# A change to a kernel

A Trainium2 kernel in raw Bass. Each change is traced through the code before it is run; then its result is given, and at the end why.

## The inputs

From the reference program:

~~~python
D_MODEL = 1024
BATCH = 1
SEQ = 256
DEPTH = 2
GRID_W = 64
CTX_LEN = 256
HEAD_DIM = 64
ATTN_SCALE = HEAD_DIM ** -0.5
BLOCK = 128
N_MIX_HEADS = D_MODEL // HEAD_DIM
A_HEADS = N_MIX_HEADS // 2
A_KV_HEADS = A_HEADS // 4
A_WINDOW = 128
B_HEADS = N_MIX_HEADS - A_HEADS
NA_KH_MAX = 8
NA_KW = 16
NA_QCOLS = 16
NA_KCOLS = 32
C_HEADS = D_MODEL // (2 * HEAD_DIM)
C_VDIM = 2 * HEAD_DIM
ROPE_THETA = 10000.0
ROPE_AXIS_DIM = HEAD_DIM // 2
FF_DIM = 256 * math.ceil(8 * D_MODEL / (3 * 256))
N_EXPERTS = 8
TOP_K = 2
EXPERT_FF = 7 * D_MODEL // 2
LN_EPS = 1e-5
N_EVEN = (DEPTH + 1) // 2
N_ODD = DEPTH // 2
DN_ALPHA = (2 * DEPTH) ** 0.25
DN_BETA = (8 * DEPTH) ** -0.25
MASK_VALUE = -1e30
A_Q = A_HEADS * HEAD_DIM
A_KV = A_KV_HEADS * HEAD_DIM
B_W = B_HEADS * HEAD_DIM
AB_SPLITS = [A_Q, A_Q + A_KV, A_Q + 2 * A_KV, A_Q + 2 * A_KV + B_W, A_Q + 2 * A_KV + 2 * B_W]
AB_IN = A_Q + 2 * A_KV + 3 * B_W
AB_OUT = A_Q + B_W
C_QK = C_HEADS * 2 * HEAD_DIM
~~~

The reference program's inputs, by name, type and shape:

~~~text
x: float32 [1, 256, 1024]
c: float32 [1, 1024]
ctx: float32 [1, 256, 1024]
c_ctx: float32 [1024]
w_mod: float32 [2, 1024, 6144]
b_mod: float32 [2, 6144]
ln_g: float32 [2, 2, 1024]
ln_b: float32 [2, 2, 1024]
w_in_ab: float32 [1, 1024, 2304]
w_out_ab: float32 [1, 1024, 1024]
sink_a: float32 [1, 8]
rpb_b: float32 [1, 8, 15, 31]
w_in_c: float32 [1, 1024, 3072]
w_out_c: float32 [1, 1024, 1024]
lam_c: float32 [1, 4, 64]
subln_c: float32 [1, 128]
w_ffn_up: float32 [1, 1024, 5632]
w_ffn_down: float32 [1, 2816, 1024]
w_router: float32 [1, 1024, 8]
w_exp_up: float32 [1, 8, 1024, 7168]
w_exp_down: float32 [1, 8, 3584, 1024]
~~~

## The kernel

This version passes the check below. Parts that the changes do not touch are left out, as marked.

~~~python
import math
from contextlib import ExitStack
import numpy as np
import concourse.bass as bass
from concourse import mybir
F32 = mybir.dt.float32
F32R = mybir.dt.float32r
U32 = mybir.dt.uint32
I32 = mybir.dt.int32
ALU = mybir.AluOpType
ACT = mybir.ActivationFunctionType
AX = mybir.AxisListType
P = 128
D = 1024
KT = D // P
SEQ = 256
CTX = 256
BLK = 4
TOK = BLK * P
DEPTH = 2
HD = 64
GRID_W = 64
ROWS = SEQ // GRID_W
# ... lines 24 to 34 left out
EFF = 3584
EFT = EFF // P
# ... lines 37 to 41 left out
CW = 2048
# ... lines 43 to 46 left out
LANE = 32
RING = 4
MRING = 8
DR = 2 * ROWS - 1
DC = 2 * NKW - 1
ZL = 2 * GRID_W - 1
C_ID, C_ROT, C_MA, C_MB, C_COS, C_SIN, C_IOTA = 0, 128, 256, 768, 832, 1088, 1344
C_ALL = 1352
NS = 3
BIG = 2 * P
SMALLS = NS * LANE
PARTS = SEQ // LANE
NC = NE * PARTS
# ... lines 60 to 96 left out
def item_constants():
# ... lines 98 to 102 left out
    cm[:, M_SUM:M_SUM + LANE] = np.tile(np.eye(LANE, dtype=np.float32), (P // LANE, 1))
# ... lines 104 to 121 left out
def trunk(nc, x, ctx_in, vecs, consts, item_consts, w_mod, ln_g, ln_b, w_in_ab, w_out_ab, sink_a, rpb, w_in_c,
          w_out_c, lam_c, subln, w_up, w_down, w_router, w_eup, w_edown, out):
    ctx = ExitStack()
    with ctx:
        base = 16512
        def sb(name, shape, dt, off):
            return nc.alloc_sbuf_tensor_at(name, shape, dt, offset=base + off)
        def sem(name):
            return ctx.enter_context(nc.semaphore(name))
        K = 1024
        X = sb("X", [P, BLK, D], F32, 0)
        HH = sb("HH", [P, KT, TOK], F32R, 16 * K)
        HL = sb("HL", [P, KT, TOK], F32R, 32 * K)
        ROWS_AT = sb("ROWS_AT", [P, KT, TOK], F32, 32 * K)
        RAW = sb("RAW", [P, RING, CW], F32, 48 * K)
        WH = sb("WH", [P, 2, CW], F32R, 80 * K)
        WL = sb("WL", [P, 2, CW], F32R, 96 * K)
        CN = sb("CN", [P, C_ALL], F32, 112 * K)
        o = 112 * K + 5440
        assert 4 * C_ALL <= 5440
        ZERO = sb("ZERO", [P, 512], F32, o); o += 2048
        VT = sb("VT", [P, 160], F32, o); o += 640
        ST = sb("ST", [P, KT, LANE], F32, o); o += 1024
# ... lines 145 to 150 left out
        R0 = 125 * K
        assert o <= R0, o
        F = sb("F", [P, KT, TOK], F32, R0)
        ROWS_PRE = sb("ROWS_PRE", [P, 2, 512], F32, R0 + 58 * K)
        RAWF = sb("RAWF", [P, 2, CW], F32, R0 + 16 * K)
        QT = sb("QT", [P, 8, TOK], F32, R0)
        KTT = sb("KTT", [P, 8, TOK], F32, R0 + 16 * K)
        V0 = sb("V0", [P, BLK, 640], F32, R0 + 32 * K)
        BIAS = sb("BIAS", [P, 2, B_HEADS, SEQ], F32, R0 + 42 * K)
        V1 = sb("V1", [P, BLK, D], F32, R0 + 32 * K)
# ... lines 161 to 165 left out
        OSB = sb("OSB", [P, D], F32, R0 + 78 * K)
        OSBX = sb("OSBX", [P, D], F32, R0 + 52 * K)
# ... lines 168 to 170 left out
        GT = sb("GT", [P, FT, TOK], F32, R0)
        GH = sb("GH", [P, 2, 4, TOK], F32R, R0 + 44 * K)
        GL = sb("GL", [P, 2, 4, TOK], F32R, 16 * K)
        T = sb("T", [P, 2, 512], F32, R0 + 60 * K)
        SUMH = sb("SUMH", [P, 2, 4, CTX], F32R, R0 + 44 * K)
        SUML = sb("SUML", [P, 2, 4, CTX], F32R, R0 + 52 * K)
        DIFH = sb("DIFH", [P, 4, CTX], F32R, R0 + 64 * K)
        DIFL = sb("DIFL", [P, 4, CTX], F32R, R0 + 68 * K)
        COMB = sb("COMB", [P, 512], F32, R0 + 80 * K)
        COMC = ZERO
        GATE = sb("GATE", [P, 2, D], F32, R0 + 64 * K)
        LNR = sb("LNR", [P, 2, D], F32, R0 + 72 * K)
        TMP = sb("TMP", [P, 512], F32, R0 + 80 * K)
        WR = sb("WR", [P, KT, LANE], F32, 113 * K)
        LSUM = sb("LSUM", [P, SEQ], F32, R0 + 48 * K)
        NST = EFT // 4
# ... lines 187 to 189 left out
        WITH2 = 4
        GATHERS = (3, 4)
        order = [(who, "u", st, kq) for st in range(NST) for who, kq in up_order]
        order += [(who, "d", st, 0) for st in range(NST) for who in (0, 1, "big", 2)]
# ... lines 194 to 200 stand in the diff
        THREES = 5
        order1 = [(0, "u", st, kq) for st in range(LEAD) for kq in range(4)]
        st0, j0 = SINGLE
        order1 += [(j0, "u", st0, 0), (j0, "u", st0, 1), ("big", "u", 0, 0), (j0, "u", st0, 2), (j0, "u", st0, 3)]
        for p, ((st0, j0), (st1, j1)) in enumerate(PAIRS[:THREES]):
            for (st, j), kqs, big in (((st0, j0), (0, 1), 0), ((st0, j0), (2, 3), None), ((st1, j1), (0,), 1),
                                      ((st1, j1), (1, 2), 2), ((st1, j1), (3,), None)):
                order1 += [(j, "u", st, kq) for kq in kqs]
                if big is not None:
                    order1.append(("big", "u", *divmod(1 + 3 * p + big, 4)))
        for n, ((st0, j0), (st1, j1)) in enumerate(PAIRS[THREES:]):
            st = 4 + n
            order1 += [(j0, "u", st0, 0), ("big", "u", st, 0), (j0, "u", st0, 1), ("big", "u", st, 1),
                       (j0, "u", st0, 2), (j0, "u", st0, 3), ("big", "u", st, 2), (j1, "u", st1, 0), (j1, "u", st1, 1),
                       (j1, "u", st1, 2), ("big", "u", st, 3), (j1, "u", st1, 3)]
        assert 1 + 3 * THREES == 4 * 4 and len(PAIRS) - THREES == NST - 4
        assert sorted(map(str, order1)) == sorted(map(str, order[:len(order1)]))
        order1 += order[len(order1):]
        CPI = len(order)
        BPI = 6 * NST
# ... lines 221 to 226 stand in the diff
        FS = sb("FS", [P, KT, NS * LANE], F32, 0)
        SEL = sb("SEL", [P, 2, NS * P], F32, 3 * K)
        GA = sb("GA", [P, EFT, BIG], F32, 16 * K)
        HE = sb("HE", [P, KT, BIG], F32R, 44 * K)
        LE = sb("LE", [P, KT, BIG], F32R, 52 * K)
        TH = sb("TH", [P, 2, 4, BIG], F32R, 44 * K)
        BH = sb("BH", [P, 2, CW], F32R, 60 * K)
        RAWA = sb("RAWA", [P, 4, CW], F32, 76 * K)
        RAWAL = sb("RAWAL", [P, 4, CW], F32R, 76 * K)
        GATE3 = sb("GATE3", [P, D], F32, R0 + 32 * K)
        TMP3 = sb("TMP3", [P, 512], F32, R0 + 36 * K)
        BACK = sb("BACK", [P, NS, 2 * P], F32, 112 * K + 512)
        BACKR = sb("BACKR", [P, NS, 2 * P], F32R, 112 * K + 512)
        YG = sb("YG", [P, NS - 1, 512], F32, 0)
        YLB = sb("YLB", [P, NS, 512], F32R, 32 * K)
# ... lines 242 to 253 stand in the diff
        AF = sb("AF", [P, 2, 512], F32, o); o += 4096
        TL = sb("TL", [P, 2, 4, BIG], F32R, 52 * K)
        SSIL = sb("SSIL", [P, NS, P], F32, o); o += 4 * NS * P
        assert o <= R0 + 60 * K
# ... lines 258 to 271 stand in the diff
            return FR0[:, k, :] if k < 4 else FR1[:, k - 4, :] if k < 6 else FR2[:, k - 6, :]
        TOKEN_PARTS = (((0, FR0),), ((4, FR1), (6, FR2)))
        MX = lambda g: SM[:, (g % 2) * 8:(g % 2) * 8 + 8]
        MM = lambda g: SM[:, 16 + (g % 2) * 4:20 + (g % 2) * 4]
# ... lines 276 to 298 left out
        POS = SR[:, 144:288].rearrange("p (b c) -> p b c", b=2)
# ... lines 300 to 308 left out
        def mod_row(u):
            if u < MOD_PRE:
                return ROWS_PRE[:, u, 0:256].rearrange("p (h q) -> p h q", h=2)
            return ROWS_AT[:, 4 + u % 2 * 2:6 + u % 2 * 2, TOK - P:TOK]
# ... lines 313 to 339 left out
        for st in range(FT // 2):
# ... lines 341 to 354 left out
        C_OUT1 = len(chunks)
# ... lines 356 to 361 left out
        for part in (("mod", 0), ("mod", 1), ("mod", 2), ("weight", 0), ("mod", 3), ("weight", 1),
                     ("mod", 4), ("mod", 5), ("mod", 6), ("mod", 7)):
            loads.append(part)
            m_next += part[0] == "mod"
# ... lines 366 to 371 left out
        assert m_next == MOD_UNITS * MQ
        early = [("weight", 0), ("weight", 1)]
        pos = {key: i for i, key in enumerate(key for key in loads if key not in early)}
        def raw(kind, c):
            if (kind, c) in early:
                return RAWF[:, c, :]
            return RAW[:, pos[kind, c] % RING, :]
        def landed(kind, c):
            if (kind, c) in early:
                return s_early[c], 16
            return s_landed[pos[kind, c] % RING], 16 * (pos[kind, c] // RING + 1)
        def kview(kind, t):
            k = {"s": 8, "m": 4, "h": 2}[kind]
            return t[:, 0:CW // 2 if kind == "h" else CW].rearrange("p (k n) -> p k n", k=k)
        def width(c):
            return CW // 2 if chunks[c][0] == "h" else CW
        s_const = sem("constants_landed")
        s_x = [sem(f"x_half_landed{half}") for half in range(2)]
        s_small = sem("small_inputs_landed")
        s_wr = sem("router_weights_landed")
# ... lines 392 to 398 stand in the diff
        s_lo = sem("weights_lo_ready")
        s_khalf = sem("first_contraction_half_used")
        s_fold = sem("norm_rows_folded")
        s_vt = sem("vectors_transposed")
# ... lines 403 to 488 left out
        s_ini = sem("expert_buffers_cleared")
# ... lines 490 to 622 left out
        def rope_tiles(l, i):
            if l == 0:
                tiles = {0: [(QT, 0), (QT, 1)], 1: [(QT, 2), (QT, 3)], 2: [(KTT, 0), (KTT, 1)]}.get(i, [])
                return [(2 * i + j, *t) for j, t in enumerate(tiles)]
            if i >= 8:
                return []
            return [(N_ROPE0 + 2 * i + j, QT if i < 4 else KTT, 2 * (i % 4) + j) for j in range(2)]
        N_ROPE0, N_ROPE = 6, 6 + 16
        def projection(l):
            every, lat = slice(0, TOK), slice(CTX, TOK)
            plan = []
            if l == 0:
                for i in range(2):
                    plan.append([(every, QT[:, 2 * i + j, :]) for j in range(2)])
                plan.append([(every, "keys of A")] + [(slice(P, 2 * P), V0[:, b, 0:P]) for b in range(BLK)])
                for i in range(2):
                    plan.append([(every, QT[:, 4 + 2 * i + j, :]) for j in range(2)])
# ... lines 640 to 642 left out
            else:
                for i in range(4):
                    plan.append([(slice(0, SEQ), QT[:, 2 * i + j, lat]) for j in range(2)])
# ... lines 646 to 650 left out
            return [(c0 + i, tiles) for i, tiles in enumerate(plan)]
        used = []
        t, kh_n, y_n = 0, 0, 0
        for l in range(2):
            for c, tiles in projection(l):
                t += len(tiles)
                kh_n += not tiles
                used.append((s_qps, t) if tiles else (s_khalf, kh_n))
            for nh in range(2):
                kh_n += 1
                y_n += len(ln_blocks(2 * l))
                used += [(s_khalf, kh_n), (s_yps, y_n)]
            if l == 0:
                used += [(s_up, 2), (s_up, 4)]
                used += [(s_prod, PROD * g + n) for g in range(FT // 2 - 1) for n in (5, 7)]
                used += [(s_dn, nh * (DU + 3) + u + 1 + 3 * (u == DU - 1)) for nh, u, _, _ in units]
        assert len(used) == C_MOE and t == NT0 + NT1
        block = ctx.enter_context(nc.Block())
        def ring_of(q, i):
# ... lines 670 to 693 stand in the diff
                q, ahead = q + CPI, 0
            else:
                ahead = 1
            if q in bigs:
                return s_bused, i * BPI + ((ahead - 1) * BPI + bigs.index(q) + 1)
            return s_sused, i * SPI + (ahead * SPI + smalls.index(q) + 1)
        def big_place(a, i):
            return (big_at1 if isinstance(i, int) else big_at)[a]
        def big_turn_bank(st, s):
            return 7 if (st, s) == (NST - 1, 1) else 6
        def unit_at(st, j, i):
            if isinstance(i, int) and st < LEAD:
                return UNITS1.index((st, j))
# ... lines 707 to 709 left out
        def small_used(who, what, st, h, i):
            if isinstance(i, int):
                return s_sused, i * SPI + (SPI + small_at1.index(order1.index((who, what, st, h))) + 1)
            return s_sused, i * SPI + (SPI + small_at.index(order.index((who, what, st, h))) + 1)
        def last_load(eng):
            eng.wait_ge(s_tab, 1)
            return eng.value_load(TAB[0:1, 0:1], min_val=1, max_val=NE - 1)
        @block.sync
        def _(sp):
            sp.dma_start(VR[:, :], vecs[0:112, :]).then_inc(s_const, 16)
            sp.dma_start(VRN[:, :], vecs[112:160, :]).then_inc(s_const, 16)
            sp.dma_start(CN[:, :], consts).then_inc(s_const, 16)
            def load_tokens(half):
                cols = slice(half * 512, (half + 1) * 512)
                for b in range(2):
                    sp.dma_start(X[:, b, cols], ctx_in[0, b * P:(b + 1) * P, cols]).then_inc(s_x[half], 16)
                    sp.dma_start(X[:, 2 + b, cols], x[0, b * P:(b + 1) * P, cols]).then_inc(s_x[half], 16)
            load_tokens(0)
            def load_mod(m):
                sp.dma_start(raw("mod", m), w_mod[m // MQ, m % MQ]).then_inc(landed("mod", m)[0], 16)
            order_of = {v: k for k, v in pos.items()}
            for what, c in loads:
                if (what, c) not in early and pos[what, c] >= RING:
                    before, cb = order_of[pos[what, c] - RING]
                    sp.wait_ge(s_lo if before == "weight" else s_modused, cb + 1)
                if what == "mod":
                    load_mod(c)
                else:
                    kind, src = chunks[c]
                    sp.dma_start(kview(kind, raw(what, c)), src).then_inc(landed(what, c)[0], 16)
                if (what, c) == ("weight", 1):
                    load_tokens(1)
# ... lines 742 to 748 stand in the diff
                    who, what, st, h = (order1 if isinstance(i, int) else order)[q]
                    if (what == "d") != (phase == "down"):
                        continue
                    if who not in e:
                        n = 3 if who == "big" else who
                        e[who] = sp.value_load(TAB[0:1, bass.ds(i + (TE + n * NI), 1)], min_val=0, max_val=NE - 1)
                    if not isinstance(i, int) or ring_of(q, i) >= MRING:
                        sp.wait_ge(*chunk_used(ring_before(q, i), i))
                    if what == "d":
                        src = w_edown[bass.ds(e[who], 1), h, st]
# ... lines 759 to 783 stand in the diff
                load_experts(i + 1, "up")
            load_experts(last_i, "down")
            sp.wait_ge(*chunk_used(2 - MRING, last_i + 1))
            sp.dma_start(LNR3[:, 0, :], ln_g[1, 1].partition_broadcast(P)).then_inc(s_lnr3, 16)
            sp.dma_start(LNR3[:, 1, :], ln_b[1, 1].partition_broadcast(P)).then_inc(s_lnr3, 16)
            for n, (b, half) in enumerate(((2, 0), (2, 1), (3, 0), (3, 1))):
                cols = slice(half * 512, (half + 1) * 512)
                sp.wait_ge(s_fin, n + 1)
                sp.dma_start(out[0, (b - 2) * P:(b - 1) * P, cols], X[:, b, cols]).then_inc(s_out, 16)
            sp.wait_ge(s_out, 64)
        @block.gpsimd
        def _(gp):
            gp.memset(ZP[:, :], 0.0).then_inc(s_zp, 1)
            gp.memset(ZERO[:, :], 0.0).then_inc(s_zero, 1)
            gp.memset(ST[:, :, 2:LANE], 0.0).then_inc(s_stz, 1)
            gp.dma_start(SINK[:, :], sink_a[0].partition_broadcast(P)).then_inc(s_small, 16)
            gp.dma_start(LAMP[:, :], lam_c[0].rearrange("a b -> (a b)").partition_broadcast(P)).then_inc(s_small, 16)
            gp.dma_start(SUBC[:, :], subln[0].rearrange("(p o) -> p o", o=1)).then_inc(s_small, 16)
            gp.wait_ge(s_zp, 1)
            for h in range(B_HEADS):
                gp.dma_start(ZP[h * DR:(h + 1) * DR, GRID_W - NKW:GRID_W - NKW + DC],
                             rpb[0, h, KH_MAX - ROWS:KH_MAX - ROWS + DR]).then_inc(s_zpl, 16)
            gp.wait_ge(s_zpl, 16 * B_HEADS)
            gp.wait_ge(s_modused, MQ * MOD_PRE)
            rows = ZP[:, 0:ZL]
            gp.dma_start(fbias, rows.unsqueeze(1).to_broadcast([B_HEADS * DR, GRID_W, ZL])).then_inc(s_fb, 16)
            gp.wait_ge(s_fb, 16)
            fb = fbias.rearrange("(h r) c z -> r h (c z)", h=B_HEADS)
            for r in range(ROWS):
                for kr in range(ROWS):
                    src = fb[kr - r + ROWS - 1][:, GRID_W - 1:GRID_W - 1 + GRID_W * (ZL - 1)]
                    src = src.rearrange("h (c y) -> c h y", y=ZL - 1)[:, :, 0:GRID_W]
                    p0 = (r % 2) * GRID_W
                    gp.dma_start(BIAS[p0:p0 + GRID_W, r // 2, :, kr * GRID_W:(kr + 1) * GRID_W], src)\
                        .then_inc(s_bl, 16)
            for p in range(3):
                if p % 2 == 0:
                    gp.wait_ge(s_otr, 16 if p == 0 else 20)
                else:
                    gp.wait_ge(s_ln, ln_before[p])
                gp.dma_start(LNR[:, 0, :], ln_g[p // 2, p % 2].partition_broadcast(P)).then_inc(s_lnr, 16)
                gp.dma_start(LNR[:, 1, :], ln_b[p // 2, p % 2].partition_broadcast(P)).then_inc(s_lnr, 16)
                if p == 2:
                    gp.dma_start(CM[:, :], item_consts).then_inc(s_cm, 16)
                    gp.memset(WR[:, :, :], 0.0).then_inc(s_wz, 1)
                    gp.wait_ge(s_wz, 1)
                    gp.dma_start(WR[:, :, 0:NE], w_router[0].rearrange("(k p) e -> p k e", p=P)).then_inc(s_wr, 16)
            gp.wait_ge(s_lnr, 96)
            gp.wait_ge(s_xh, ln_before[2] + 2)
# ... lines 833 to 840 stand in the diff
            def mm3(ps, ah, al, bh, bl, start, stop):
                mm(ps, ah, bh, start=start, stop=False)
                mm(ps, ah, bl, start=False, stop=False)
                return mm(ps, al, bh, start=False, stop=stop)
# ... lines 845 to 850 left out
            def mod_columns(u):
                pe.wait_ge(s_modrow, u + 1)
                bank, at = column_place(u)
                for h in range(2):
                    last = nc.tensor.transpose(PS[:, bank, at + h * P:at + (h + 1) * P], mod_row(u)[:, h, :], ident)
                last.then_inc(s_modcol, 1)
            def mod_chunk(m):
                u, q = divmod(m, MQ)
                bank, at = mod_place(u)
# ... lines 860 to 863 left out
                for k in range(2):
                    for j in range(4):
                        last = mm(PS[j * LANE:(j + 1) * LANE, bank, at:at + 256], ST[:, 2 * q + k, :], w[:, k, j, :],
# ... lines 867 to 925 left out
            def h_halves():
                for n, b in enumerate(ln_blocks(0)):
# ... lines 928 to 938 left out
                    for dt in range(KT):
                        bank, at = half_place(1, turn, dt)
# ... lines 941 to 944 left out
            def turn_latents(n):
# ... lines 946 to 950 left out
                for dt in range(KT):
                    bank, at = half_place(2, 0, dt)
# ... lines 953 to 956 left out
            def turn_context(part):
# ... lines 958 to 962 left out
                for dt in range(4 * part, 4 * part + 4):
                    bank, at = half_place(2, 1, dt)
# ... lines 965 to 1075 left out
            def attention0():
# ... lines 1077 to 1079 left out
                def scores(gi, b, g, units):
                    nk = n_keys(0, b)
                    for j in units:
# ... lines 1083 to 1085 left out
                        qt, half, kt = head_of(0, g, j)
# ... lines 1087 to 1136 left out
            def attention1():
                pe.wait_ge(s_qdr, NT0 + NT1)
                pe.wait_ge(s_rope, N_ROPE)
                def scores(i):
                    gi, (b, g) = NG0 + i, groups[1][i]
                    for j in range(4):
                        if i >= 1:
                            pe.wait_ge(s_exp, 4 * (gi - 1) + j + 1)
                        qt, half, kt = head_of(1, g, j)
# ... lines 1146 to 1350 left out
            def gather_small(dt):
                n = (NS - 1) * LANE
                for b in range(2):
                    last = mm(PS[:, 6, dt * n:(dt + 1) * n], X[:, 2 + b, dt * P:(dt + 1) * P],
                              SEL[:, b, LANE:SMALLS], start=(b == 0), stop=(b == 1))
                if dt == KT - 1:
                    last.then_inc(s_gat, 2)
            def gather(half):
                for dt in range(4 * half, 4 * half + 4):
                    at = dt % 4 * SMALLS
                    for b in range(2):
                        last = mm(PS[:, 2 + half, at:at + SMALLS], X[:, 2 + b, dt * P:(dt + 1) * P],
                                  SEL[:, b, 0:SMALLS], start=(b == 0), stop=(b == 1))
                last.then_inc(s_gat, 1)
            def scatter_split(bank, b, j, start, last_half=False):
                lo = YLB[:, j, :] if last_half else YLO[:, j, :] if j < 2 else YLX[:, :]
                at = BACKR[:, j, b * P:(b + 1) * P]
                mm(PS[:, bank, :], at, YSH[:, j, :], start=start, stop=False)
                return mm(PS[:, bank, :], at, lo, start=False, stop=(j == NS - 1))
# ... lines 1370 to 1380 left out
            def experts():
                def phases(i):
                    first = isinstance(i, int)
                    def big_up(st, kq):
                        a = 4 * st + kq
                        if st == 0 and kq % 2 == 0:
                            pe.wait_ge(s_he, i * 2 + (kq // 2 + 1))
# ... lines 1388 to 1393 left out
                        for g in range(2):
                            if kq == 0 and st >= 1:
                                pe.wait_ge(s_bmul if g else s_bsil, i * (2 * NST) + 2 * st)
                            if kq == 0 and st == 0 and g and not first:
                                pe.wait_ge(s_bsum, i * 4)
                            for k in range(2):
                                kt = kq * 2 + k
                                for s in range(2):
                                    sl = slice(s * P, (s + 1) * P)
                                    last = mm3(PS[:, 2 * g + s, :], HE[:, kt, sl], LE[:, kt, sl],
                                               wh[:, k, g, :], wl[:, k, g, :], kt == 0, kt == KT - 1)
                        last.then_inc(s_bused, 1)
                    def small_up(st, j, kq):
                        n = unit_at(st, j, i)
                        q = (order1 if first else order).index((j, "u", st, kq))
                        if kq == 0:
# ... lines 1410 to 1413 left out
                        if n == 0:
                            if first:
                                pe.wait_ge(s_gf0, kq + 1)
                            else:
                                pe.wait_ge(s_gev, i * 2 + (kq // 2 + 1))
# ... lines 1419 to 1430 stand in the diff
                        pe.wait_ge(s_sev, i * UPI + (n + 1))
                        if n >= 1:
                            pe.wait_ge(s_smul, i * UPI + n)
# ... lines 1434 to 1451 left out
                    def back_turn(part):
                        if part == 0:
# ... lines 1454 to 1457 left out
                        for m in range(4 * part, min(4 * part + 4, 2 * NS)):
# ... lines 1459 to 1477 left out
                    def small_down(nh, st, j, more):
                        q = order.index((j, "d", st, nh))
# ... lines 1480 to 1487 left out
                        pe.wait_ge(*expert_landed(q, i))
                        w = kview("m", expert_raw(q, i))
                        for k in range(4):
                            last = mm(PS[k * LANE:(k + 1) * LANE, 4 + j, :], GS[:, j, st * 4 + k, :], w[:, k, :],
                                      start=(st == 0), stop=(st == NST - 1))
                        last.then_inc(s_sused, 1)
                    def up_head():
                        for kq in range(4):
                            small_up(0, 0, kq)
# ... lines 1497 to 1565 left out
                    def up():
# ... lines 1567 to 1665 left out
        def _(act):
            fn = nc.scalar.activation
            done = [0]
            def split(upto):
                for c in range(done[0], min(upto, C_MOE)):
                    act.wait_ge(*landed("weight", c))
                    if c >= 2:
                        act.wait_ge(*used[c - 2])
# ... lines 1674 to 1678 left out
            def mod_row_out(u):
                bank, at = mod_place(u)
# ... lines 1681 to 1777 left out
            def attention1():
# ... lines 1779 to 1789 left out
                def squares(i):
                    q, g = i // 4, i % 4
                    act.wait_ge(s_osb, i + 1)
                    for h in range(2):
                        at = 2 * g + h
                        fn(TQ[:, :], osb1(q)[:, at * P:(at + 1) * P], ACT.Square,
                           accum_out=SS(q)[:, at:at + 1]).then_inc(s_sqa, 1)
# ... lines 1797 to 1842 left out
            def modulate(h, turn, dts):
                l, seg = h // 2, 3 * (h % 2)
                half, toks = half_tokens(h, turn)
                for dt in dts:
                    act.wait_ge(s_hps, h_before[h] + turn * KT + min(dt // 2 * 2 + 2, KT))
                    bank, at = half_place(h, turn, dt)
# ... lines 1849 to 1892 left out
            def product_hi(i):
                nh, u, nk, k0 = units[i]
                if i >= 2:
                    act.wait_ge(*used[C_DN + i - 2])
                act.wait_ge(s_mul, min(k0 + nk, FT))
                fn(down_hi(i)[:, 0:nk, :], GT[:, k0:k0 + nk, :], ACT.Copy).then_inc(s_gh, 1)
            def token_sum_hi(n):
# ... lines 1900 to 1902 left out
                dst, src = ((SUMH[:, 0], F[:, 4:8, CTX:TOK]), (DIFH[:, :, :], F[:, 0:4, CTX:TOK]),
                            (SUMH[:, 1], F[:, 0:4, 0:CTX]), (HH[:, 0:4, CTX:TOK], F[:, 4:8, 0:CTX]))[n]
                fn(dst, src, ACT.Copy).then_inc(s_shi, 1)
            def quarter_hi(n):
# ... lines 1907 to 1911 left out
                elif m in WEIGHT_SUMS:
                    act.wait_ge(s_wsum, 4 * g + WEIGHT_SUMS.index(m) + 1)
# ... lines 1914 to 1971 left out
            act.wait_ge(*used[C_MOE - 1])
            def gathered(i, half):
                act.wait_ge(s_gat, i * 2 + (half + 1))
                for dt in range(4 * half, 4 * half + 4):
                    at = dt % 4 * SMALLS
# ... lines 1977 to 1979 left out
            def tokens_hi(i, kh):
                if not isinstance(i, int):
                    act.wait_ge(s_bused, i * BPI + (kh - 1))
                elif kh == 1:
                    act.wait_ge(s_hfv, KT // 2)
                for k, src in TOKEN_PARTS[kh]:
                    n = src.shape[1]
                    last = fn(HE[:, k:k + n, :], src[:, :, :], ACT.Copy)
                last.then_inc(s_heh, 1)
            def out_hi(j, nh, i):
                if nh == 0:
                    act.wait_ge(s_back01, i + 1)
                act.wait_ge(*small_used(j, "d", NST - 1, nh, i))
# ... lines 1993 to 1996 left out
            for dt in range(KT):
                act.wait_ge(s_gfp, dt // 4 + 1)
                last = fn(FS[:, dt, 0:LANE], PS[:, dt // 4, dt % 4 * LANE:(dt % 4 + 1) * LANE], ACT.Identity,
# ... lines 2000 to 2002 left out
            def gathered_small():
                n = (NS - 1) * LANE
                act.wait_ge(s_gat, 2)
                for dt in range(KT):
                    last = fn(FS[:, dt, LANE:NS * LANE], PS[:, 6, dt * n:(dt + 1) * n], ACT.Identity,
                              bias=MODC[:, 1, 24 + dt, 0:1], scale=MODC[:, 1, 32 + dt, 0:1])
                last.then_inc(s_gev, 2)
            def phases(i):
                def big_hi(a):
                    act.wait_ge(*expert_landed(big_place(a, i), i))
                    if a >= 2 or not isinstance(i, int):
                        act.wait_ge(s_bused, i * BPI + (a - 1))
                    fn(BH[:, a % 2, :], expert_raw(big_place(a, i), i), ACT.Copy).then_inc(s_bhi, 1)
# ... lines 2016 to 2031 left out
                def small_copy(st, j):
                    n = unit_at(st, j, i)
                    act.wait_ge(*small_used(j, "u", st, 3, i))
# ... lines 2035 to 2042 left out
                def back_copy(part):
                    act.wait_ge(s_gtp, i * 2 + (part + 1))
                    n = 2 - part
                    fn(BACK[:, 2 * part:2 * part + n, :],
# ... lines 2047 to 2055 stand in the diff
                    gathered_small()
                    small_silu(2, 0)
                    big_hi(0)
                    small_copy(3, 0)
# ... lines 2060 to 2063 left out
                def up_pairs():
                    small_silu(LEAD - 1, 0)
                    big_hi(1)
                    small_copy(*SINGLE)
                    before = SINGLE
                    for p, ((st0, j0), (st1, j1)) in enumerate(PAIRS[:THREES]):
                        a = 1 + 3 * p
                        small_silu(*before)
# ... lines 2072 to 2090 left out
                        before = (st1, j1)
                    for p, (u0, u1) in enumerate(PAIRS[THREES:]):
                        a = 4 * (4 + p)
                        small_silu(*before)
# ... lines 2095 to 2103 left out
                        before = u1
                def up():
                    if isinstance(i, int):
# ... lines 2107 to 2171 left out
        def _(dve):
# ... lines 2173 to 2191 left out
            for l in range(DEPTH):
                for seg in (1, 4):
                    at = VT[:, l * 48 + seg * 8:l * 48 + seg * 8 + 8]
                    link(v.tensor_scalar(at, at, 1.0, None, ALU.add))
            def mod_columns(u):
                dve.wait_ge(s_modcol, u + 1)
                bank, at = column_place(u)
# ... lines 2199 to 2202 left out
                else:
                    l, seg = divmod(u, 6)
                    cols = MODC[:, l, seg * 8:seg * 8 + 8, :].rearrange("p (h j) s -> p h j s", h=2)
                    at = l * 48 + seg * 8
# ... lines 2207 to 2696 left out
            pos = POS[:, :, 0:NC].rearrange("p b (e t) -> p b e t", t=PARTS)
# ... lines 2698 to 2719 left out
            v.tensor_copy(TAB[:, TE:TE + n], PS[0:1, 3, 72:72 + n]).then_inc(s_tab, 1)
# ... lines 2721 to 2745 left out
            def tokens_lo(i, kh):
                dve.wait_ge(s_heh, i * 2 + (kh + 1))
                for k, src in TOKEN_PARTS[kh]:
                    n = src.shape[1]
                    last = v.tensor_tensor(LE[:, k:k + n, :], src[:, :, :], HE[:, k:k + n, :].bitcast(F32), ALU.subtract)
                last.then_inc(s_he, 1)
# ... lines 2752 to 2758 left out
            def add_back(part, bank, count):
                dve.wait_ge(s_sc2, count)
                v.tensor_tensor(ACC[part][:, :], ACC[part][:, :], PS[:, bank, :], ALU.add).then_inc(s_myd, 1)
# ... lines 2762 to 2784 left out
            def last_sums(i):
                gate = GATE3[:, 512:1024]
                e = slot_loads(i, TE, NE - 1, (NS,))[NS]
                def small_last(j):
                    dve.wait_ge(*small_used(j, "d", NST - 1, 1, i))
# ... lines 2790 to 2801 left out
                dve.wait_ge(*small_used(NS - 1, "d", NST - 1, 1, i))
# ... lines 2803 to 2813 left out
                for n in range(2):
                    xb = X[:, 2 + n, :]
                    link(v.scalar_tensor_tensor(xb, xb, MV[:, n, 0:1], LNR3[:, 0, :], ALU.subtract, ALU.mult))
                    dve.wait_ge(s_std, 11 + n)
                    link(v.reciprocal(RS[:, n:n + 1], SQ[:, n:n + 1]))
                    for h in range(2):
                        cols = slice(h * 512, (h + 1) * 512)
                        v.scalar_tensor_tensor(X[:, 2 + n, cols], X[:, 2 + n, cols], RS[:, n:n + 1], LNR3[:, 1, cols],
# ... lines 2822 to 2830 left out
            def phases(i):
                first = isinstance(i, int)
                def big_lo(a):
                    dve.wait_ge(s_bhi, i * BPI + (a + 1))
                    v.tensor_tensor(expert_low(big_place(a, i), i), expert_raw(big_place(a, i), i), BH[:, a % 2, :].bitcast(F32),
# ... lines 2836 to 2850 left out
                    v.tensor_tensor(GS[:, j, 4 * st:4 * st + 4, :].rearrange("p (a h) t -> p h a t", h=2),
                                    PS[:, 7, 0:256].rearrange("p (h a t) -> p h a t", h=2, a=4)[:, :, 2:4, :],
                                    SSIL[:, j, :].rearrange("p (h a t) -> p h a t", h=2, a=2),
                                    ALU.mult).then_inc(s_smul, 1)
# ... lines 2855 to 2865 stand in the diff
                    big_lo(1)
                    before = SINGLE
                    for p, ((st0, j0), (st1, j1)) in enumerate(PAIRS[:THREES]):
                        a = 1 + 3 * p
                        small_product(*before)
# ... lines 2871 to 2880 left out
                        before = (st1, j1)
                    for p, (u0, u1) in enumerate(PAIRS[THREES:]):
                        a = 4 * (4 + p)
                        small_product(*before)
# ... lines 2885 to 2891 left out
                        big_product(4 + p)
                        before = u1
                    small_product(*before)
                def up():
# ... lines 2896 to 2901 stand in the diff
                            small_product(st - 1, 2)
                        big_lo(4 * st + 1)
                        if st == 0:
                            dve.wait_ge(s_bsum, i * 4)
# ... lines 2906 to 2919 left out
                def down(more):
# ... lines 2921 to 2945 left out
                    if more:
                        half_lo(0, 1, i)
                        half_lo(1, 1, i)
                        tokens_lo(i + 1, 0)
                        phases(i + 1)[2](0)
                        big_sum(1, i)
                        tokens_lo(i + 1, 1)
                        half_lo(2, 1, i)
                return up, down, big_lo
# ... lines 2955 to 2963 left out
def in_chunks(w, axes):
    w = w.transpose(axes)
    return np.ascontiguousarray(w).reshape(*w.shape[:-2], CW)
# ... lines 2967 to 2994 left out
~~~

## The check

Each version is built for the chip and then run in the instruction-level simulator with its race detector on. The run must end, and the outputs must be finite and agree with the reference within bounds. A version can fail by a data race, a semaphore race, a deadlock, NaN or inf, wrong values, a read of memory that it has not written, or a refusal by the build. The simulator fills memory that was never written with NaN and refuses most reads of bytes that still belong to an earlier tile.

## Change 1, to the kernel above

~~~diff
--- before.py
+++ after.py
@@ -194,7 +194,6 @@
         order += [(who, "d", st, 1) for st in range(NST) for who in (0, "big", 1, 2)[:4 if st < WITH2 else 3]]
         order += [(2, "d", st, 1) for st in range(WITH2, NST)]
         LEAD = 4
-        aside = (0, 1, 2, 3, 12, 13, 14, 15)
         UNITS1 = [(st, 0) for st in range(LEAD)] + [(st, j) for st in range(LEAD) for j in (1, 2)]
         SINGLE, *PAIRS = UNITS1[LEAD:] + [(st, j) for st in range(LEAD, NST) for j in range(NS)]
         PAIRS = [PAIRS[n:n + 2] for n in range(0, len(PAIRS), 2)]
@@ -221,6 +220,10 @@
         SPI = CPI - BPI
         big_at = [q for q, o in enumerate(order) if o[0] == "big"]
         small_at = [q for q, o in enumerate(order) if o[0] != "big"]
+        late = [order1.index((0, "u", LEAD, kq)) for kq in range(2)]
+        statics = [*range(4 * LEAD), *late]
+        aside = (4, 5, 6, 7, 8, 13, 14, 15, *late)
+        last_loaded_first = (5, 14, *late, 4, 13, 6, 7, 8, 15)
         big_at1 = [q for q, o in enumerate(order1) if o[0] == "big"]
         small_at1 = [q for q, o in enumerate(order1) if o[0] != "big"]
         assert CPI % MRING == 0 and len(big_at) == BPI
@@ -242,12 +245,11 @@
         FR0 = sb("FR0", [P, 4, SEQ], F32, R0 + 36 * K)
         FR1 = sb("FR1", [P, 2, SEQ], F32, 6 * K)
         FR2 = sb("FR2", [P, 2, SEQ], F32, 112 * K + 512 + NS * 2 * P * 4 + 2048)
-        ASIDE = [sb(f"ASIDE{n}", [P, CW], F32, at) for n, at in
-                 enumerate((48 * K, 56 * K, 64 * K, 16 * K,
-                            R0 + 40 * K + 4 * NS * EFT * LANE, 24 * K, 32 * K, R0 + 72 * K))]
+        HHW = sb("HHW", [P, KT, TOK], F32, 16 * K)
+        HLW = sb("HLW", [P, KT, TOK], F32, 32 * K)
         RAWB = sb("RAWB", [P, MRING - 4, CW], F32, R0)
         RAWBL = sb("RAWBL", [P, MRING - 4, CW], F32R, R0)
-        LNR3 = sb("LNR3", [P, 2, D], F32, R0 + 16 * K)
+        LNR3 = sb("LNR3", [P, 2, D], F32, R0)
         GS = sb("GS", [P, NS, EFT, LANE], F32, R0 + 40 * K)
         o = R0 + 40 * K + 4 * NS * EFT * LANE
         MT = sb("MT", [P, 2, 512], F32, o); o += 4096
@@ -258,14 +260,18 @@
         CM = sb("CM", [P, CM_ALL], F32, R0 + 60 * K)
         o = R0 + 60 * K + 4 * CM_ALL + (-4 * CM_ALL) % 32
         SR = sb("SR", [P, 368], F32, o); o += 4 * 368
-        TAB = sb("TAB", [1, 96], I32, o); o += 4 * 96
+        TAB = sb("TAB", [1, 96], I32, 112 * K + 5440 + 2048 + 640)
         SST = sb("SST", [P, 3, 256], F32, o)
         YLX = sb("YLX", [P, 512], F32R, o); o += 3072
+        LATE = [sb(f"LATE{n}", [P, 8, 256], F32, o + n * 4 * CW) for n in range(2)]
+        assert o + 8 * CW <= R0 + 82624 + 2048
         YLO = sb("YLO", [P, NS - 1, 512], F32R, o)
         o += 4096
         YS = sb("YS", [P, NS, 512], F32, o)
         YSH = sb("YSH", [P, NS, 512], F32R, o); o += 6144
         assert o <= R0 + 82624, o - R0
+        ASIDE = [sb(f"ASIDE{n}", [P, 8, 256], F32, at) for n, at in
+                 enumerate((48 * K, 56 * K, 64 * K, R0 + 40 * K + 4 * NS * EFT * LANE))]
         o = 112 * K + 512 + NS * 2 * P * 4
         ACC = [sb(f"ACC{i}", [P, 512], F32, at) for i, at in enumerate((108 * K, 110 * K, R0 + 82624, o))]
         def expert_tokens(k):
@@ -392,7 +398,7 @@
         s_landed = [sem(f"raw_landed{i}") for i in range(RING)]
         s_early = [sem(f"first_weights_landed{i}") for i in range(2)]
         s_mland = [sem(f"expert_raw_landed{i}") for i in range(MRING)]
-        s_aside = s_landed[0:3] + [sem(f"first_expert_aside_landed{n}") for n in range(3, len(aside))]
+        s_aside = s_landed + s_early + [sem(f"first_expert_aside_landed{n}") for n in range(RING + 2, len(aside))]
         s_stz = sem("silu_c_pad_zeroed")
         s_modused = sem("mod_chunk_used")
         s_hi = sem("weights_hi_ready")
@@ -670,24 +676,32 @@
             if isinstance(i, int):
                 return q - sum(at < q for at in aside)
             return q - len(aside)
+        static_place = {0: QT[:, :, 0:CTX], 1: QT[:, :, CTX:TOK], 4: HLW[:, :, 0:CTX], 5: HLW[:, :, CTX:TOK],
+                        6: ASIDE[0][:, :, :], 7: ASIDE[1][:, :, :], 8: ASIDE[2][:, :, :],
+                        13: HHW[:, :, 0:CTX], 14: HHW[:, :, CTX:TOK], 15: ASIDE[3][:, :, :],
+                        late[0]: LATE[0][:, :, :], late[1]: LATE[1][:, :, :]}
         def expert_raw(q, i):
-            if isinstance(i, int) and q in aside:
-                return ASIDE[aside.index(q)][:, :]
             slot = ring_of(q, i) % MRING
             return RAWB[:, slot, :] if slot < 4 else RAWA[:, slot - 4, :]
+        def up_columns(q, i):
+            if isinstance(i, int) and q in static_place:
+                return static_place[q]
+            return expert_raw(q, i).rearrange("p (c n) -> p c n", c=8)
         def expert_low(q, i):
             slot = ring_of(q, i) % MRING
             return RAWBL[:, slot, :] if slot < 4 else RAWAL[:, slot - 4, :]
         def expert_landed(q, i):
             if isinstance(i, int) and q in aside:
-                n = aside.index(q)
-                return s_aside[n], 16 + (16 * len(range(n, len(pos), RING)) if n < 3 else 0)
+                n = last_loaded_first.index(q)
+                before = len(range(n, len(pos), RING)) if n < RING else 1 if n < RING + 2 else 0
+                return s_aside[n], 16 * before + 16
             r = ring_of(q, i)
             return s_mland[r % MRING], i * (16 * CPI // MRING) + 16 * (r // MRING + 1)
         def ring_before(q, i):
             if not isinstance(i, int):
                 return q - MRING
-            return [n for n in range(CPI) if n not in aside][ring_of(q, i) - MRING]
+            before = [n for n in range(CPI) if n not in aside][ring_of(q, i) - MRING]
+            return 1 if before == 0 else before
         def chunk_used(q, i):
             bigs, smalls = (big_at1, small_at1) if isinstance(i, int) else (big_at, small_at)
             if q < 0:
@@ -742,7 +756,8 @@
             def load_static(q):
                 who, what, st, kq = order1[q]
                 assert (who, what) == (0, "u") and (q in aside or ring_of(q, 0) < MRING)
-                sp.dma_start(expert_raw(q, 0), w_eup[0, st, kq]).then_inc(expert_landed(q, 0)[0], 16)
+                src = w_eup[0, st, kq].rearrange("p (c n) -> p c n", c=8)
+                sp.dma_start(up_columns(q, 0), src).then_inc(expert_landed(q, 0)[0], 16)
             def load_experts(i, phase, qs=range(CPI)):
                 e = {}
                 for q in qs:
@@ -759,25 +774,29 @@
                     else:
                         src = w_eup[bass.ds(e[who], 1), st, h]
                     sp.dma_start(expert_raw(q, i), src.rearrange("e p n -> p (e n)")).then_inc(expert_landed(q, i)[0], 16)
+            sp.wait_ge(*used[C_OUT1 - 1])
+            for q in (0, 4, 13):
+                load_static(q)
             sp.wait_ge(s_sc, 4 * (NG0 + NG1))
-            for q in (4, 5, 6, 7):
+            for q in (1, 2, 3):
                 load_static(q)
             for c in range(C_OUT1, C_MOE):
                 slot = pos["weight", c] % RING
                 if slot < 3:
                     sp.wait_ge(s_lo, c + 1)
-                    load_static(slot)
+                    load_static(6 + slot)
                 if c == C_OUT1 + 1:
                     sp.wait_ge(s_otp, 4)
-                    load_static(12)
+                    load_static(15)
             sp.wait_ge(s_lo, C_MOE)
             sp.wait_ge(*used[C_MOE - 1])
-            for q in (3, 8, 9, 10, 11, 13, 14):
+            for q in (5, 9, 10, 11, 12, 14):
                 load_static(q)
             sp.wait_ge(s_ln, ln_before[3])
-            load_static(15)
+            for q in late:
+                load_static(q)
             sp.wait_ge(s_tab, 1)
-            load_experts(0, "up", range(4 * LEAD, CPI))
+            load_experts(0, "up", [q for q in range(CPI) if q not in statics])
             last_i = last_load(sp)
             with sp.Fori(0, last_i) as i:
                 load_experts(i, "down")
@@ -833,8 +852,11 @@
             gp.wait_ge(s_hps, h_before[3] + 4)
             gp.tensor_tensor(X[:, 3, :], X[:, 3, :], LNR[:, 0, :], ALU.mult).then_inc(s_gpx, 1)
             gp.wait_ge(s_sel, 1)
-            for part in range(4):
+            gp.wait_ge(*small_used(0, "u", LEAD - 1, 3, 0))
+            for part in (0, 1, 3):
                 gp.memset(ACC[part][:, :], 0.0).then_inc(s_ini, 1)
+            gp.wait_ge(*small_used(0, "u", LEAD, 1, 0))
+            gp.memset(ACC[2][:, :], 0.0).then_inc(s_ini, 1)
         @block.tensor
         def _(pe):
             mm = nc.tensor.matmul
@@ -1419,12 +1441,12 @@
                         if first and n == UNITS1.index((0, 1)) and kq == 0:
                             pe.wait_ge(s_gev, 2)
                         pe.wait_ge(*expert_landed(q, i))
-                        w = expert_raw(q, i).rearrange("p (k a n) -> p k a n", k=2, a=4)
+                        w = up_columns(q, i)
                         for k in range(2):
                             kt = 2 * kq + k
                             for a in range(4):
                                 last = mm(PS[a * LANE:(a + 1) * LANE, sum_bank(n), 0:256],
-                                          FS[:, kt, j * LANE:(j + 1) * LANE], w[:, k, a, :],
+                                          FS[:, kt, j * LANE:(j + 1) * LANE], w[:, 4 * k + a, :],
                                           start=(kt == 0), stop=(kt == KT - 1))
                         last.then_inc(s_sused, 1)
                     def small_turn(n):
@@ -2047,9 +2069,9 @@
                        PS[:, 6, 0:n * 2 * P].rearrange("p (n q) -> p n q", n=n), ACT.Copy).then_inc(s_gtc, 1)
                 def up_head():
                     small_copy(0, 0)
-                    tokens_hi(i, 0)
                     small_copy(1, 0)
                     small_silu(0, 0)
+                    tokens_hi(i, 0)
                     tokens_hi(i, 1)
                     small_copy(2, 0)
                     small_silu(1, 0)
@@ -2855,11 +2877,10 @@
                 def up_head():
                     small_product(0, 0)
                     tokens_lo(i, 0)
+                    tokens_lo(i, 1)
                     small_product(1, 0)
-                    tokens_lo(i, 1)
                     small_product(2, 0)
                     big_lo(0)
-                    dve.wait_ge(s_ini, 4)
                     select_weighted(i)
                 def up_pairs():
                     small_product(LEAD - 1, 0)
@@ -2896,6 +2917,7 @@
                     if first:
                         up_head()
                         up_pairs()
+                        dve.wait_ge(s_ini, 4)
                         return
                     for st in range(NST):
                         if st >= 1:
~~~

### Trace

1. Hunks in order.
- `aside` becomes (4,5,6,7,8,13,14,15,*late), with `late`, `statics` and `last_loaded_first` new.
- `ASIDE` shrinks to four buffers. `HHW` (16K), `HLW` (32K) and `LATE` are new views, and `LNR3` moves to R0.
- `TAB` moves to 112K+8128.
- `s_aside` reuses `s_landed` and `s_early`.
- `static_place`, `up_columns`, `expert_landed` and `ring_before` change.
- The SP static loads are reordered.
- The gpsimd memsets of `ACC` get new waits.
- PE reads `w[:, 4 * k + a, :]`.
- ACT moves `tokens_hi(i, 0)` and DVE moves `tokens_lo(i, 1)`. The wait on `s_ini` moves to the end of `up`.

2. Indices. NST=7. `SINGLE` is (0,1), and the pairs begin [(0,2),(1,1)], [(1,2),(2,1)], [(2,2),(3,1)], [(3,2),(4,0)]. Lead 16 and single 5 give 21; each pair of three bigs takes 11, so p=3 starts at 54. Unit (4,0) kq 0 stands at 59 and kq 1 at 61, hence late=[59,61]. Both have who=0, so the assert in `load_static` holds.

3. Ring slots, first item. The chunks not aside are 0,1,2,3,9,10,11,12, in slots 0 to 7. Chunk 16 has ring 8 and reuses slot 0; chunk 17 has ring 9 and slot 1. Chunks 0 and 1 are interleaved in QT: `QT[:, :, 0:CTX]` spans all of R0..R0+16K, so it touches both slots. Could 16 overwrite chunk 1? `return 1 if before == 0 else before` makes 16 wait for chunk 1, and PE uses 0 before 1. Closed.

4. Counts across items. CPI=168, of which 158 are in the ring for the first item. For dynamic q=0, r=-10: slot 6, value i*336 + 16*(-2+1) = 320 at i=1. Slot 6 received r=6,14,...,150, which is 19 loads or 304, so the next makes 320. For q=2, r=-8: slot 0, value 336; slot 0 had 20 loads (320), so the next is 336. At the handover, int q=111 gives r=101 and dynamic q=112 gives r=102. The counts agree.

5. `LNR3` is 8 KiB at R0, which is slot 0. The kept wait `chunk_used(2 - MRING, last_i + 1)` names q=162 of the last item. r=152, 152%8=0, so it is slot 0. The old place was slot 2 with r=154. The move matches the shift of two.

6. Semaphores. q5, 14, 59 and 61 take `s_landed[0..3]`, 4 and 13 take `s_early`, and 6, 7, 8 and 15 take four own ones; that is 10 in all. Previous increments are `len(range(n, len(pos), RING))` for the ring and 1 for early. Could a wait for an old raw load be met by the new increment? The loads on `s_landed` follow `sp.wait_ge(s_lo, C_MOE)` and `used[C_MOE - 1]`, so all those weights are consumed. The early ones follow `used[C_OUT1 - 1]`. Closed.

7. Early loads 0, 4 and 13 follow the last layer-1 projection. `QT` context columns: layer 1 writes `QT[:, 2 * i + j, lat]`, and the cosine table is 256 wide, so the queries lie in the latent half. Chunks 4 and 13 take the context columns of HL and HH. `mod_row` uses `ROWS_AT[..., TOK - P:TOK]`, outside columns 0:256. Whether attention 1 puts its transposed output only in latent columns stands in omitted lines; no printed line writes the context half then. Chunk 1 (latent QT) and chunks 2, 3 (KTT) wait for `s_sc` at all scores.

8. Chunks 6, 7 and 8 go to 48K, 56K and 64K, each after the `s_lo` of the raw slot there. 9 to 12 go to 76K..108K after all weights, with 5 and 14 beside them. 15 takes the MT/AF bytes (exactly 8192) where 12 was, with the same `s_otp` wait. First writers of MT or AF are omitted. If `small_copy(0, 0)` wrote there it would already have overwritten the old chunk 12, and `small_copy(3, 0)` itself waits for 15.

9. Overwrites by expert buffers. HE is 44K..52K and meets chunks 4 and 5 (to 48K) and 6 (48K..56K). `small_copy(1, 0)` waits for small chunk (1,0) kq 3, which is 7, and `tokens_hi(i, 0)` now comes after it. Does the ScalarE queue order this? The Trainium skill (ScalarE/VectorE queues, PSUM page) gives strict FIFO, and the semaphore wait precedes the write. LE (52K..60K) follows `s_heh`. BH[0] (60K..68K) meets 7 and 8; `big_hi(0)` comes after `small_copy(2, 0)`, so 11 is used. GA (16K..44K) meets 4, 5, 13 and 14; it is written only after big chunks, later in PE order than 15. Closed.

10. Does the reordering close a cycle? ACT: copy 0, copy 1, silu 0, hi 0, hi 1, copy 2. DVE: product 0, lo 0, lo 1, product 1. Copy 1 needs only small unit 1 on PE, which waits for no token split. Lo 1 needs hi 1, which precedes copy 2 and depends only on `s_hfv`. Product 1 then needs silu 1, after copy 2, which needs unit 2. The printed turn wait `s_smul` >= n only asks for earlier products. No cycle in the printed lines; the body of PE `up_head` is partly omitted.

11. `LATE` space. The new assert requires LATE base + 16384 <= R0+84672; the base is R0+61440+4*CM_ALL+1472+3072 (plus alignment). That needs 4*CM_ALL <= 2304, or CM_ALL <= 576. CM_ALL is omitted; moving TAB (384 bytes) out looks fitted to this sum. The end, 16512+128000+84672 = 229184, is under 229376.

12. Who else uses LATE's bytes? GATE, LNR and TMP are earlier norm work; the load waits `s_ln` at `ln_before[3]`, the wait of the old chunk 15 on LNR's full 8 KiB. YLO, YS and YSH come with the downs, after 61. ACC[2] (R0+82624, 2048 bytes) can overlap LATE1, and its memset waits `small_used(0, "u", LEAD, 1, 0)`, chunk 61. Closed.

13. `TAB` at 112K+8128..8512 lies in ST (8128..9152). ACC[3] is 3584..5632 and FR2 is 5632..7680: neither meets it. ST feeds the modulation matmuls, all done before routing writes TAB.

14. `s_ini`: the fourth increment follows chunk 61. DVE waits after `up_pairs()`, when PE has passed 61 with no need of ACC. The printed use of ACC is `add_back`, after the ups. `select_weighted` no longer waits; its body is omitted, but its name and the four cleared buffers give it no ACC operand.

15. PE operand: ring chunks split into 8 columns of 256, and index 4*k+a equals the old (k, a). The static DMA writes the same c order, so values match. Matmul remains F32 against F32, N=256.

16. Weighing. The riskiest accesses are the early loads into the context halves of QT, HH and HL, closed by `used[C_OUT1 - 1]` and the latent-only writes, and LATE1 over ACC[2], closed by the wait on chunk 61. Unseen lines leave a small risk of a race or of the space assert. The forecast is that the check is passed.

Verdict before the run: it passes the check (chance of passing: 75 in 100).

### Result

The version passed the check. It also gave the right result on a Trainium2 chip.

## Why change 1 passed

A near version failed with a semaphore race:

~~~text
SemaphoreRace: Activation (I-15141) waits for semaphore $108 raw_landed3 >= 432, which can be met by SP (I-371) (incremented it to 432) and also by SP (I-383) (incremented it to 448): on hardware the wait may pass after either.
~~~

From that version to this one:

~~~diff
--- before.py
+++ after.py
@@ -224,4 +224,5 @@
         statics = [*range(4 * LEAD), *late]
         aside = (4, 5, 6, 7, 8, 13, 14, 15, *late)
+        last_loaded_first = (5, 14, *late, 4, 13, 6, 7, 8, 15)
         big_at1 = [q for q, o in enumerate(order1) if o[0] == "big"]
         small_at1 = [q for q, o in enumerate(order1) if o[0] != "big"]
@@ -249,5 +250,5 @@
         RAWB = sb("RAWB", [P, MRING - 4, CW], F32, R0)
         RAWBL = sb("RAWBL", [P, MRING - 4, CW], F32R, R0)
-        LNR3 = sb("LNR3", [P, 2, D], F32, R0 + 16 * K)
+        LNR3 = sb("LNR3", [P, 2, D], F32, R0)
         GS = sb("GS", [P, NS, EFT, LANE], F32, R0 + 40 * K)
         o = R0 + 40 * K + 4 * NS * EFT * LANE
@@ -692,5 +693,5 @@
         def expert_landed(q, i):
             if isinstance(i, int) and q in aside:
-                n = aside.index(q)
+                n = last_loaded_first.index(q)
                 before = len(range(n, len(pos), RING)) if n < RING else 1 if n < RING + 2 else 0
                 return s_aside[n], 16 * before + 16
~~~

The easiest place to break is the reuse of `s_landed` and `s_early` for the first expert's aside chunks. In the near version `n = aside.index(q)` gave chunks 4, 5, 6 and 7 the four `s_landed` semaphores. Chunks 6, 7 and 8 are loaded inside the loop over `range(C_OUT1, C_MOE)` after only `sp.wait_ge(s_lo, c + 1)`, 7 and 8 of them while later weights can still be in flight. Chunk 7 therefore added 16 to `raw_landed3` before anything ordered it behind ScalarE's wait for 432 or behind the increments that this wait counts. The message shows exactly that pair of values: 432, then 448 by a second SP DMA. The message does not name the chunk, but in the near version only `aside.index(7)`, which is 3, puts an aside chunk on `s_landed[3]`.

`last_loaded_first = (5, 14, *late, 4, 13, 6, 7, 8, 15)` puts 5, 14, 59 and 61 on `s_landed`. All four are issued after `sp.wait_ge(s_lo, C_MOE)` and `sp.wait_ge(*used[C_MOE - 1])`, so every weight wait has passed. Chunks 4 and 13 take `s_early`, behind `used[C_OUT1 - 1]`; 6, 7, 8 and 15 have their own semaphores.

The diff also moves `LNR3` from R0 + 16K to R0. That does not touch `raw_landed3`, so it is not the fault in the message. It is a separate repair: the kept wait covers chunk 162, which is in slot 0, and not slot 2, as step 5 works out.

The rule comes from the message: a wait that can also be met by a later increment, ordered neither after the wait nor after the increments it counts, is a race. The Trainium skill's DMA page supports it on hardware: with two DMAs in flight on one semaphore, the later one's increments can fill the earlier one's count.

The trace in hindsight. The forecast was right. Step 6 decided it: it set out the mapping of ten chunks to semaphores and asked whether an old raw wait could be met by a new increment, the very fault of the near version, and closed it with the `s_lo, C_MOE` wait. Step 7 rested partly on left-out lines for who writes the context halves, step 8 for the first writers of MT and AF, step 10 for PE's `up_head`, step 11 on the unprinted `CM_ALL` and step 14 on the body of `select_weighted`. The pass settles that the new space assert holds, that no deadlock arises and that the simulator finds no race there. The chip run shows a right result, not an absence of races.

To carry over. When new DMA loads reuse semaphores of an older stream, map each load to its semaphore by issue order and check that, before the first new load is issued, the last old wait on that semaphore is known to have passed or the increments it counts are known to have landed.
